# A change to a kernel

A Trainium2 kernel in raw Bass for eight cores. Each change is traced through the code before it is run; then its result is given, and at the end why.

## The inputs

From the reference program:

~~~python
D_MODEL = 1024
BATCH = 4
SEQ = 4096
DEPTH = 1
N_META = 16
CONV_WIDTH = D_MODEL
CONV_KERNEL = 31
POOL_WIDTH = D_MODEL
POOL_WINDOWS = (2, 4, 8, 16)
N_POOL_GROUPS = len(POOL_WINDOWS)
POOL_GROUP_DIM = POOL_WIDTH // N_POOL_GROUPS
N_BRANCHES = 2
D_FF = int(math.ceil(8 * D_MODEL / 3 / 256) * 256)
D_IN = 2 * CONV_WIDTH + POOL_WIDTH + N_BRANCHES * D_MODEL
RMS_EPS = 1e-6
LN_EPS = 1e-5
kernel_name = "hybrid_conv_pool_gated_encoder_block"
def setup_inputs(seed: int = 0) -> dict:
    key = jax.random.key(seed)
    ks = jax.random.split(key, 24)
    f32 = jnp.float32
    L, D = DEPTH, D_MODEL
    def nrm(k, shape, fan_in):
        return jax.random.normal(k, shape, f32) * (fan_in ** -0.5)
    def gain(k, shape):
        return 1.0 + 0.05 * jax.random.normal(k, shape, f32)
    return {
        "x": jax.random.normal(ks[0], (BATCH, SEQ, D), f32),
        "meta_tokens": jax.random.normal(ks[1], (N_META, D), f32),
        "g_mix": gain(ks[2], (L, D)),
        "w_in": nrm(ks[3], (L, D, D_IN), D),
        "b_gate": 0.02 * jax.random.normal(ks[4], (L, N_BRANCHES * D), f32),
        "w_dw": nrm(ks[5], (L, CONV_KERNEL, CONV_WIDTH), CONV_KERNEL),
        "b_dw": 0.02 * jax.random.normal(ks[6], (L, CONV_WIDTH), f32),
        "ln_g": gain(ks[7], (L, CONV_WIDTH)),
        "ln_b": 0.02 * jax.random.normal(ks[8], (L, CONV_WIDTH), f32),
        "w_conv_out": nrm(ks[9], (L, CONV_WIDTH, D), CONV_WIDTH),
        "w_pool": nrm(ks[10], (L, N_POOL_GROUPS, POOL_GROUP_DIM, POOL_GROUP_DIM), POOL_GROUP_DIM),
        "pool_scale": gain(ks[11], (L, POOL_WIDTH)),
        "w_pool_out": nrm(ks[12], (L, POOL_WIDTH, D), POOL_WIDTH),
        "w_o": nrm(ks[13], (L, D, D), D),
        "g_ffn": gain(ks[14], (L, D)),
        "w_ffn_gate": nrm(ks[15], (L, D, D_FF), D),
        "w_ffn_up": nrm(ks[16], (L, D, D_FF), D),
        "w_ffn_down": nrm(ks[17], (L, D_FF, D), D_FF),
        "g_final": gain(ks[18], (D,)),
    }
~~~

## The kernel

This version passes the check below.

~~~python
import collections
import numpy as np
import ml_dtypes
import concourse.bass as bass
import concourse.mybir as mybir
from concourse.bass_utils import run_bass_kernel_spmd
F32 = mybir.dt.float32
BF16 = mybir.dt.bfloat16
ALU = mybir.AluOpType
AF = mybir.ActivationFunctionType
D = 1024
KC = 8
SEQ = 4096
BATCH = 4
NMETA = 16
DFF = 2816
NFC = DFF // 128
NCORES = 8
TOK = 2048
TT = 512
NB = TOK // TT
HALO = 15
NPC = 5
PW = 416
EXT = NPC * PW
HE = EXT // 2
HP = PW // 2
NG = 16
KW = 31
WINS = (2, 4, 8, 16)
RMS_EPS = 1e-6
LN_EPS = 1e-5
NSLOT = 9
PIECES = ((0, 160), (160, 256), (416, 320), (736, 416), (1152, 448), (1600, 480))
NX = len(PIECES)
RW = TOK // 2 + 12
RWP = 1040
THIRDS = ((0, 672), (672, 672), (1344, 704))
S_W = 720
GRAN = 32
QSTRIDE = 1 << 22
PSUM_BASE = 1 << 21
(PC_BGA, PC_BGB, PC_PSC, PC_GMIX, PC_GFFN, PC_GFIN) = range(0, 48, 8)
PC_BDW, PC_LNG, PC_LNB = 48, 64, 80
PC_COLS = 96
class Prod:
    def __init__(self, sem):
        self.sem = sem
        self.count = 0
class Rec(Prod):
    def __init__(self, name, sem, is_pe=False):
        super().__init__(sem)
        self.name = name
        self.is_pe = is_pe
        self.ops = []
        self.waited = {}
class Sched:
    def __init__(self):
        self.bases = {}
        self.lw = {}
        self.rd = {}
        self.gcache = {}
    def gran(self, ap):
        name = ap.tensor.name
        if name not in self.bases:
            return ()
        key = (name, ap.offset, tuple(ap.ap), str(ap.dtype))
        g = self.gcache.get(key)
        if g is not None:
            return g
        base, row = self.bases[name]
        esz = mybir.dt.size(ap.dtype)
        prow, pcnt = [int(v) for v in list(ap.ap)[0]]
        p0 = (int(ap.offset) * esz) // row
        off = (int(ap.offset) * esz) % row
        pstep = max(1, prow * esz // row)
        quads = range(p0 // 32, (p0 + (pcnt - 1) * pstep) // 32 + 1)
        dims = [(int(s), int(c)) for (s, c) in list(ap.ap)[1:]] or [(1, 1)]
        ls, lc = dims[-1]
        span = ((lc - 1) * abs(ls) + 1) * esz
        offs = [off]
        for (s, c) in dims[:-1]:
            if s == 0 or c == 1:
                continue
            offs = [o + i * s * esz for o in offs for i in range(c)]
        gs = set()
        for o in offs:
            lo = (base + o) // GRAN
            hi = (base + o + span - 1) // GRAN + 1
            for q in quads:
                gs.update(range(lo + q * QSTRIDE, hi + q * QSTRIDE))
        g = frozenset(gs)
        self.gcache[key] = g
        return g
    def _deps(self, rg, wg, prod, val):
        deps = {}
        def upd(p, v):
            if deps.get(p, 0) < v:
                deps[p] = v
        lw, rd = self.lw, self.rd
        for g in rg:
            w = lw.get(g)
            if w is not None:
                upd(*w)
        for g in wg:
            w = lw.get(g)
            if w is not None:
                upd(*w)
            r = rd.get(g)
            if r:
                for p, v in r.items():
                    upd(p, v)
        for g in rg:
            r = rd.get(g)
            if r is None:
                rd[g] = {prod: val}
            else:
                r[prod] = val
        for g in wg:
            lw[g] = (prod, val)
            rd[g] = None
        return deps
    def _waits(self, rec, deps):
        for p, v in deps.items():
            if p is rec:
                if rec.is_pe:
                    continue
                assert v <= rec.count, "self-dependency on unsignaled op"
            if rec.waited.get(p, 0) >= v:
                continue
            rec.waited[p] = v
            rec.ops.append(("wait", p.sem, v))
    def _sets(self, reads, writes, xr, xw):
        rg = set(xr)
        for a in reads:
            rg.update(self.gran(a))
        wg = set(xw)
        for a in writes:
            wg.update(self.gran(a))
        return rg, wg
    def op(self, rec, fn, reads, writes, signal=True):
        rg, wg = self._sets(reads, writes, (), ())
        deps = self._deps(rg, wg, rec, rec.count + 1)
        self._waits(rec, deps)
        rec.ops.append(("ins", fn, signal))
        if signal:
            rec.count += 1
    def dma(self, rec, dsem, out_ap, in_ap, xr=(), xw=(), val=None):
        rg, wg = self._sets([in_ap], [out_ap], xr, xw)
        if val is None:
            val = dsem.count + 16
        deps = self._deps(rg, wg, dsem, val)
        if deps.get(dsem) == val:
            del deps[dsem]
        self._waits(rec, deps)
        rec.ops.append(("dma", out_ap, in_ap, dsem.sem))
        dsem.count += 16
    def wait_prod(self, rec, prod, val=None):
        val = prod.count if val is None else val
        if val > 0 and rec.waited.get(prod, 0) < val:
            rec.waited[prod] = val
            rec.ops.append(("wait", prod.sem, val))
def replay(e, rec):
    for o in rec.ops:
        if o[0] == "wait":
            e.wait_ge(o[1], o[2])
        elif o[0] == "ins":
            r = o[1](e)
            if o[2]:
                r.then_inc(rec.sem, 1)
        else:
            e.dma_start(out=o[1], in_=o[2]).then_inc(o[3], 16)
def build_nc():
    nc = bass.Bass("TRN2", target_bir_lowering=False)
    S = Sched()
    def din(name, shape, dt=F32):
        return nc.dram_tensor(name, list(shape), dt, kind="ExternalInput")
    xp_d = din("xp", [128, KC * EXT])
    xr_d = din("xr", [NB, 128, KC * TT])
    w_in = din("w_in", [40, 128, 1024])
    w_co = din("w_conv_out", [8, 128, 1024])
    w_pl = din("w_pool", [4, 128, 512])
    w_po = din("w_pool_out", [8, 128, 1024])
    w_o = din("w_o", [8, 128, 1024])
    w_fg = din("w_ffn_gate", [NFC, 128, 1024])
    w_fu = din("w_ffn_up", [NFC, 128, 1024])
    w_fd = din("w_ffn_down", [8, 128, NFC * 128])
    pc_d = din("pc", [128, PC_COLS])
    ic_d = din("invc", [128, 32])
    em_d = din("emask", [128, 32], BF16)
    wd_d = din("wdw", [128, NG * 32])
    pm_d = din("pmask", [128, 128])
    out_d = nc.dram_tensor("out", [NB, 128, KC * TT], F32, kind="ExternalOutput")
    h1_d = nc.dram_tensor("h1d", [NB, 128, KC * TT], F32, kind="Internal")
    a_d = nc.dram_tensor("ad", [KC, 128, 2, HE], BF16, kind="Internal")
    base0 = (nc.sbuf_base + 63) // 64 * 64
    top = nc.sbuf_top
    cur = [base0]
    uid = [0]
    def at(name, shape, dt, off):
        uid[0] += 1
        t = nc.alloc_sbuf_tensor_at(f"{name}", list(shape), dt, offset=off)
        row = int(np.prod(shape[1:])) * mybir.dt.size(dt)
        assert off + row <= top, (name, off + row, top)
        S.bases[t.name] = (off, row)
        return t
    def reserve(nbytes):
        off = cur[0]
        cur[0] += (nbytes + 63) // 64 * 64
        assert cur[0] <= top, (cur[0], top)
        return off
    def alloc(name, shape, dt):
        return at(name, shape, dt, reserve(int(np.prod(shape[1:])) * mybir.dt.size(dt)))
    pc = alloc("pc_s", [128, PC_COLS], F32)
    ones = alloc("ones_s", [128, 128], F32)
    invc = alloc("invc_s", [128, 32], F32)
    emask = alloc("emask_s", [128, 32], BF16)
    eps = alloc("eps_s", [128, 2], F32)
    tmp8 = alloc("tmp8", [128, 8], F32)
    oA = reserve(KC * EXT * 2)
    oB = reserve(KC * EXT * 4)
    oM = reserve(KC * TOK * 2)
    oW = reserve(16384)
    oS = reserve(NSLOT * 2048)
    NZT = 21
    oZ = reserve(NZT * 2048)
    uT = at("uT", [128, KC, 2, HE], BF16, oA)
    psb = [at(f"psb{c}", [128, EXT], F32, oB + c * EXT * 4) for c in range(KC)]
    sqx = at("sqx", [128, KC, EXT], F32, oB)
    mT = at("mT", [128, KC, 2, TOK // 2], BF16, oM)
    slot = [at(f"wslot{i}", [128, 1024], BF16, oS + i * 2048) for i in range(NSLOT)]
    slotf = [at(f"wslotf{i}", [128, 512], F32, oS + i * 2048) for i in range(NSLOT)]
    def dof(g, h):
        return oB + (g // 2) * EXT * 4 + (2 * (g % 2) + h) * 2048
    d_sb = [[at(f"d{g}_{h}", [128, TT], F32, dof(g, h)) for h in range(2)] for g in range(NG)]
    actX = [[at(f"ax{g}_{h}", [128, TT], BF16, dof(g, h)) for h in range(2)] for g in range(NG)]
    actT = [[at(f"act{c}_{b}", [128, TT], BF16, dof(2 * c + b % 2, b // 2) + 1024) for b in range(NB)]
            for c in range(KC)]
    mrg = [[at(f"mrg{c}_{b}", [128, TT], BF16, dof(2 * c + b % 2, b // 2)) for b in range(NB)]
           for c in range(KC)]
    acc_s = at("acc_s", [128, TOK // 2], F32, oW)
    acc_q = at("acc_q", [128, TOK // 2], F32, oW + 4096)
    wdw = at("wdw_s", [128, NG, 32], F32, oW + 8192)
    pmask = at("pmask_s", [128, 128], F32, oW + 10240)
    weff = at("weff", [128, KC, 1024], BF16, oW)
    xoffs = [oM, oM + 160 * 32, oM + 416 * 32, oZ, oZ + 416 * 32, oW]
    xb = [at(f"xb{i}", [128, KC, n], F32, o) for i, ((_, n), o) in enumerate(zip(PIECES, xoffs))]
    z = oZ
    rep = [at(f"rep{i}", [128, 4, RWP], BF16, z + i * 4 * RWP * 2) for i in range(2)]
    z += 2 * 4 * RWP * 2
    cw = [at(f"cw{i}", [128, 4, 4, 32], BF16, z + i * 1024) for i in range(4)]
    z += 4096
    dsq = [at(f"dsq{i}", [128, TT], F32, z + i * 2048) for i in range(2)]
    z += 4096
    sg = [at(f"sg{i}", [128, PW], F32, z + i * PW * 4) for i in range(2)]
    z += 2 * PW * 4
    aT = [at(f"aT{i}", [128, 2, HE], BF16, z + i * EXT * 2) for i in range(2)]
    z += 2 * EXT * 2
    s1 = at("s1", [128, S_W], F32, z)
    s2 = at("s2", [128, S_W], F32, z + S_W * 4)
    z += 2 * S_W * 4
    assert z <= oZ + NZT * 2048, (z - oZ, NZT * 2048)
    zt = [at(f"zt{i}", [128, TT], F32, oZ + i * 2048) for i in range(NZT)]
    h1b = [at("h1b0", [128, KC, TT], F32, oM), at("h1b1", [128, KC, TT], F32, oM + 16384),
           at("h1b2", [128, KC, TT], F32, oZ + 16384), at("h1b3", [128, KC, TT], F32, oW)]
    sq1 = [at(f"sq1_{i}", [128, TT], F32, oZ + i * 2048) for i in range(3)]
    ac1 = [at(f"ac1_{i}", [128, TT], F32, oZ + 6144 + i * 2048) for i in range(2)]
    sgf = [at(f"sgf{i}", [128, TT], F32, oZ + 10240 + i * 2048) for i in range(3)]
    vT = at("vT", [128, KC, TOK], BF16, oA)
    foff = [oM + i * 4096 for i in range(8)] + [oW + i * 4096 for i in range(4)] + \
           [oB + i * 4096 for i in range(10)]
    fT = [at(f"fT{j}", [128, TOK], BF16, foff[j]) for j in range(NFC)]
    FDB = NFC * 128 * 2
    fdoff = [oB + 40960 + i * FDB for i in range(4)] + [oZ + 16384 + i * FDB for i in range(4)]
    assert fdoff[3] + FDB <= oM and fdoff[7] + FDB <= oZ + NZT * 2048 + 2048
    wfd = [at(f"wfd{c}", [128, NFC, 128], BF16, fdoff[c]) for c in range(KC)]
    h2b = [at("h2b0", [128, KC, TT], F32, oA), at("h2b1", [128, KC, TT], F32, oA + 16384),
           at("h2b2", [128, KC, TT], F32, oS)]
    psum = []
    for i in range(8):
        t = nc.alloc_psum_tensor(f"ps{i}", [128, 512], F32)
        S.bases[t.name] = (PSUM_BASE * GRAN + i * 2048, 2048)
        psum.append(t)
    ring = [0]
    def nb():
        b = ring[0]
        ring[0] = (b + 1) % 6
        return psum[b]
    def sem(name):
        return nc.alloc_semaphore(name)
    PE = Rec("pe", sem("s_pe"), is_pe=True)
    ACT = Rec("act", sem("s_act"))
    DVE = Rec("dve", sem("s_dve"))
    POOL = Rec("pool", sem("s_pool"))
    SP = Rec("sp", sem("s_sp"))
    def dsem(name):
        return Prod(sem(name))
    cst = dsem("d_const")
    pcs = dsem("d_pc")
    wds = dsem("d_wdw")
    pms = dsem("d_pmask")
    slot_sem = [dsem(f"d_slot{i}") for i in range(NSLOT)]
    x_sem = [dsem(f"d_x{i}") for i in range(NX)]
    rep_sem = [dsem(f"d_rep{i}") for i in range(2)]
    ad_sem = [dsem(f"d_ad{i}") for i in range(4)]
    rg_sem = [dsem(f"d_rg{i}") for i in range(2 * KC)]
    h1_sem = [dsem(f"d_h1{i}") for i in range(NB)]
    sp_sem = [dsem(f"d_sp{i}") for i in range(NB)]
    fd_sem = [dsem(f"d_fd{i}") for i in range(KC)]
    h2_sem = [dsem(f"d_h2{i}") for i in range(3)]
    out_sem = dsem("d_out")
    def mm(out, lhsT, rhs, start, stop, signal=None):
        S.op(PE, lambda e: e.matmul(out, lhsT=lhsT, rhs=rhs, start=start, stop=stop),
             [lhsT, rhs], [out], signal=stop if signal is None else signal)
    def act(out, in_, func, bias=None, scale=1.0):
        kw = {}
        reads = [in_]
        if bias is not None:
            kw["bias"] = bias
            reads.append(bias)
        if not isinstance(scale, float):
            reads.append(scale)
        S.op(ACT, lambda e: e.activation(out=out, in_=in_, func=func, scale=scale, **kw), reads, [out])
    def tt(eng, out, a, b, op):
        S.op(eng, lambda e: e.tensor_tensor(out=out, in0=a, in1=b, op=op), [a, b], [out])
    def ts(eng, out, a, s, op):
        S.op(eng, lambda e: e.tensor_scalar(out=out, in0=a, scalar1=s, scalar2=None, op0=op),
             [a] + ([] if isinstance(s, float) else [s]), [out])
    def stt(eng, out, a, s, b, op0, op1):
        S.op(eng, lambda e: e.scalar_tensor_tensor(out=out, in0=a, scalar=s, in1=b, op0=op0, op1=op1),
             [a, b] + ([] if isinstance(s, float) else [s]), [out])
    def pcc(col, c):
        return pc[:, col + c:col + c + 1]
    wl = []
    for c in range(KC):
        wl.append((f"pool{c}", w_in.ap()[16 + c], False))
    for c in range(KC):
        wl.append((f"val{c}", w_in.ap()[c], False))
        wl.append((f"gate{c}", w_in.ap()[8 + c], False))
    def wl_gate(n, c):
        wl.append((f"g{n}{c}", w_in.ap()[(24 if n == "A" else 32) + c], False))
    def wl_po(n):
        wl.append((f"po{n}", w_po.ap()[n], False))
    wl_gate("A", 0)
    wl_gate("A", 1)
    wl_gate("B", 0)
    for g in range(4):
        wl.append((f"wpl{g}", w_pl.ap()[g], True))
    wl_po(0)
    wl_po(1)
    wl_gate("B", 1)
    for n in range(2, KC):
        wl_po(n)
    for c in range(2, KC):
        wl_gate("A", c)
        wl.append((f"co{c - 2}", w_co.ap()[c - 2], False))
        wl_gate("B", c)
    wl.append(("co6", w_co.ap()[6], False))
    wl.append(("co7", w_co.ap()[7], False))
    for c in range(KC):
        wl.append((f"wo{c}", w_o.ap()[c], False))
    for j in range(NFC):
        wl.append((f"fg{j}", w_fg.ap()[j], False))
        wl.append((f"fu{j}", w_fu.ap()[j], False))
    free = collections.deque(range(NSLOT))
    wnext = [0]
    whome = {}
    def load_one():
        name, src, raw = wl[wnext[0]]
        wnext[0] += 1
        s = free.popleft()
        whome[name] = s
        dst = slotf[s][:] if raw else slot[s][:]
        S.dma(POOL, slot_sem[s], dst, src)
    def prefetch():
        while free and wnext[0] < len(wl):
            load_one()
    def w(name, k=None, n0=None, n1=None):
        s = whome[name]
        if k is None:
            return slot[s][:, n0:n1]
        return slot[s][:, k * 128:(k + 1) * 128]
    def release(*names):
        for n in names:
            free.append(whome.pop(n))
        prefetch()
    bg = collections.deque()
    def pump(n):
        for _ in range(n):
            if bg:
                bg.popleft()()
    def pump_until(done, key):
        while key not in done:
            bg.popleft()()
    def x_load(p):
        o, n = PIECES[p]
        S.dma(SP if p == 0 else POOL, x_sem[p], xb[p][:].rearrange("p k t -> p (k t)"), xp_d.ap()[:, KC * o:KC * (o + n)])
    x_load(0)
    S.dma(SP, pcs, pc[:], pc_d.ap())
    for (o, i_) in ((invc[:], ic_d.ap()), (emask[:], em_d.ap())):
        S.dma(SP, cst, o, i_, val=32)
    for p in range(NX):
        if p:
            x_load(p)
        if p < 4:
            load_one()
            load_one()
    prefetch()
    S.op(DVE, lambda e: e.memset(ones[:], 1.0 / D), [], [ones[:]])
    S.op(DVE, lambda e: e.memset(eps[:, 0:1], RMS_EPS), [], [eps[:, 0:1]])
    S.op(DVE, lambda e: e.memset(eps[:, 1:2], LN_EPS), [], [eps[:, 1:2]])
    e_rms, e_ln = eps[:, 0:1], eps[:, 1:2]
    act(tmp8[:, 0:1], e_rms, AF.Ln, bias=e_rms)
    def par(ap):
        return ap.rearrange("p (e x) -> p e x", e=2)
    def alt(ap):
        return ap.rearrange("p (x e) -> p e x", e=2)
    def s1_squares(p):
        o, n = PIECES[p]
        x = xb[p]
        sq = sqx[:, :, o:o + n]
        if p < 3:
            act(sq[:, 0:4, :], x[:, 0:4, :], AF.Square)
            tt(DVE, sq[:, 4:8, :], x[:, 4:8, :], x[:, 4:8, :], ALU.mult)
            tt(DVE, sq[:, 0:4, :], sq[:, 0:4, :], sq[:, 4:8, :], ALU.add)
            tt(DVE, sq[:, 0:2, :], sq[:, 0:2, :], sq[:, 2:4, :], ALU.add)
            tt(DVE, sq[:, 0, :], sq[:, 0, :], sq[:, 1, :], ALU.add)
            return
        eng = DVE if p == 3 else POOL
        for h in range(4):
            act(sq[:, 2 * h:2 * h + 2, :], x[:, 2 * h:2 * h + 2, :], AF.Square)
        tt(eng, sq[:, 0:2, :], sq[:, 0:2, :], sq[:, 2:4, :], ALU.add)
        tt(eng, sq[:, 4:6, :], sq[:, 4:6, :], sq[:, 6:8, :], ALU.add)
        tt(eng, sq[:, 0:2, :], sq[:, 0:2, :], sq[:, 4:6, :], ALU.add)
        tt(eng, sq[:, 0, :], sq[:, 0, :], sq[:, 1, :], ALU.add)
    def s1_norm(p):
        o, n = PIECES[p]
        st = psum[6][:, 0:n]
        mm(st, ones[:], sqx[:, 0, o:o + n], True, True)
        act(st, st, AF.Ln, bias=e_rms)
        act(psum[7][:, 0:n], st, AF.Exp, scale=-0.5)
        for k in range(KC):
            stt(DVE, uT[:, k, :, o // 2:(o + n) // 2], par(xb[p][:, k, :]), pcc(PC_GMIX, k), par(psum[7][:, 0:n]),
                ALU.mult, ALU.mult)
    def pool_tile(p, c):
        o, n = PIECES[p]
        b = nb()
        for k in range(KC):
            mm(par(b[:, 0:n]), w(f"pool{c}", k), uT[:, k, :, o // 2:(o + n) // 2], k == 0, k == KC - 1)
        act(alt(psb[c][:, o:o + n]), par(b[:, 0:n]), AF.Copy)
        if p == NX - 1:
            release(f"pool{c}")
    def tiles(ps, cs):
        for c in cs:
            for p in ps:
                pool_tile(p, c)
    s1_squares(0)
    s1_norm(0)
    s1_squares(1)
    tiles((0,), (0, 1))
    s1_norm(1)
    tiles((1,), (0, 1))
    s1_squares(2)
    tiles((0, 1), (2, 3))
    s1_norm(2)
    tiles((0, 1), (4, 5))
    s1_squares(3)
    tiles((2,), range(6))
    s1_squares(4)
    s1_norm(3)
    tiles((0, 1, 2), (6, 7))
    tiles((3,), range(2))
    s1_squares(5)
    s1_norm(4)
    tiles((3,), range(2, KC))
    tiles((4,), range(1))
    s1_norm(5)
    tiles((4,), range(1, KC))
    tiles((5,), range(KC))
    S.dma(SP, wds, wdw[:].rearrange("p g n -> p (g n)"), wd_d.ap())
    S.dma(SP, pms, pmask[:], pm_d.ap())
    win_done = set()
    def windows(c):
        g = c // 2
        wd = WINS[g]
        out = []
        for ti, (t0, n) in enumerate(THIRDS):
            lo = t0 + HALO - wd // 2
            width = n + wd - 1
            step, tgl = 1, 0
            src = psb[c][:, lo:lo + width]
            while step < wd:
                nw = width - step
                dst = (s1, s2)[tgl][:, 0:nw]
                out.append(lambda dst=dst, a=src[:, 0:nw], b=src[:, step:step + nw]:
                           tt(DVE, dst, a, b, ALU.add))
                src, width = dst, nw
                step *= 2
                tgl ^= 1
            assert width == n
            def fin(src=src, t0=t0, n=n, ti=ti):
                stt(DVE, mT[:, c, :, t0 // 2:(t0 + n) // 2], alt(src), 1.0 / wd,
                    alt(psb[c][:, HALO + t0:HALO + t0 + n]), ALU.mult, ALU.subtract)
                if ti == 2:
                    tt(DVE, tmp8[:], src[:, n - 8:n], invc[:, g * 8:(g + 1) * 8], ALU.mult)
                    tt(DVE, mT[:, c, :, TOK // 2 - 4:TOK // 2], alt(tmp8[:]),
                       alt(psb[c][:, HALO + TOK - 8:HALO + TOK]), ALU.subtract)
                    win_done.add(c)
            out.append(fin)
        return out
    for c in range(KC):
        bg.extend(windows(c))
    def build_cw(g):
        o = cw[g % 4][:].rearrange("p j q (m e) -> p (j q) m e", e=2)
        i0 = emask[:].rearrange("p (m e) -> p m e", e=2).unsqueeze(1).to_broadcast([128, 16, 16, 2])
        ws = wdw[:, g, :]
        i1 = ws.rearrange("p (n e) -> p n e", e=2).unsqueeze(2).to_broadcast([128, 16, 16, 2])
        S.op(POOL, lambda e: e.tensor_tensor(out=o, in0=i0, in1=i1, op=ALU.mult), [emask[:], ws], [cw[g % 4][:]])
    def vg(c):
        for p in range(NPC):
            sl = slice(p * HP, (p + 1) * HP)
            bv, bg_ = nb(), nb()
            for k in range(KC):
                mm(par(bg_[:, 0:PW]), w(f"gate{c}", k), uT[:, k, :, sl], k == 0, k == KC - 1)
            for k in range(KC):
                mm(par(bv[:, 0:PW]), w(f"val{c}", k), uT[:, k, :, sl], k == 0, k == KC - 1)
            s_ = sg[p % 2][:]
            act(s_, bg_[:, 0:PW], AF.Sigmoid)
            tt(DVE, aT[c % 2][:, :, sl], par(bv[:, 0:PW]), par(s_), ALU.mult)
            if p == 2:
                a_out(c, 0, 3 * HP)
            pump(2)
        a_out(c, 3 * HP, HE)
        release(f"gate{c}", f"val{c}")
    def a_out(c, lo, hi):
        h = 0 if lo == 0 else 1
        S.dma(SP, ad_sem[2 * (c % 2) + h], a_d.ap()[c][:, :, lo:hi], aT[c % 2][:, :, lo:hi], xw=[("ad", c, h)])
    def im2col(c):
        for h in range(2):
            S.wait_prod(SP, ad_sem[2 * (c % 2) + h], 16 * (c // 2 + 1))
        for i in range(2):
            tot = rep_sem[i].count + 16 * 8
            for j in range(4):
                for r in range(2):
                    src = bass.AP(a_d, (128 * c + 64 * i + 16 * j) * EXT + HE * r, [[EXT, 16], [1, 4], [1, RW]])
                    S.dma(SP, rep_sem[i], rep[i][r::2, j, 0:RW], src, val=tot)
    def conv(c):
        pump_until(win_done, c)
        for g in (2 * c, 2 * c + 1):
            for h in range(2):
                ps = nb()
                for q in range(4):
                    for j in range(4):
                        o = ps[32 * j:32 * j + 32, :]
                        lt = cw[g % 4][:, j, q, :]
                        x0 = h * TT + 4 * q
                        r_ = rep[g % 2][:, j, x0:x0 + TT]
                        S.op(PE, lambda e, o=o, lt=lt, r_=r_, q=q, j=j: e.matmul(
                            o, lhsT=lt, rhs=r_, start=(q == 0), stop=(q == 3), tile_position=(0, 32 * j)),
                            [lt, r_], [o], signal=(q == 3 and j == 3))
                bd = pc[:, PC_BDW + g:PC_BDW + g + 1]
                act(d_sb[g][h][:], ps[:], AF.Identity, bias=bd)
                tok = slice(h * TT, (h + 1) * TT)
                dq = acc_q[:, tok] if g == 0 else dsq[h][:]
                act(dq, ps[:], AF.Square, bias=bd)
                if g == 1:
                    tt(DVE, acc_s[:, tok], d_sb[0][h][:], d_sb[1][h][:], ALU.add)
                elif g > 1:
                    tt(DVE, acc_s[:, tok], acc_s[:, tok], d_sb[g][h][:], ALU.add)
                if g > 0:
                    tt(POOL, acc_q[:, tok], acc_q[:, tok], dq, ALU.add)
                pump(1)
            if g + 4 < NG:
                build_cw(g + 4)
    for g in range(4):
        build_cw(g)
    vg(0)
    im2col(0)
    vg(1)
    for c in range(2, KC):
        vg(c)
        conv(c - 2)
        im2col(c - 1)
    zfree = collections.deque(range(NZT))
    def ztile():
        return zfree.popleft()
    def tile_mm(wname, rhs, weff_c=None):
        b = nb()
        for k in range(KC):
            lhsT = w(wname, k) if weff_c is None else weff[:, k, weff_c * 128:(weff_c + 1) * 128]
            mm(b[:], lhsT, rhs(k), k == 0, k == KC - 1)
        return b
    def u_rhs(b):
        x0 = (HALO + b % 2) // 2 + (b // 2) * TT
        return lambda k: uT[:, k, 1 - b % 2, x0:x0 + TT]
    sA = {}
    t2 = {}
    def A(c, b):
        ps = tile_mm(f"gA{c}", u_rhs(b))
        i = sA[c, b] = ztile()
        act(zt[i][:], ps[:], AF.Sigmoid, bias=pcc(PC_BGA, c))
    def Bm(c, b):
        ps = tile_mm(f"gB{c}", u_rhs(b))
        i = t2[c, b] = ztile()
        act(zt[i][:], ps[:], AF.Sigmoid, bias=pcc(PC_BGB, c))
    def P(c, b):
        ps = tile_mm(None, lambda k: mT[:, k, b % 2, (b // 2) * TT:(b // 2 + 1) * TT], weff_c=c)
        i = t2[c, b]
        tt(DVE, zt[i][:], ps[:], zt[i][:], ALU.mult)
    ln_done = set()
    def C(c, b):
        ps = tile_mm(f"co{c}", lambda k: actT[k][b][:])
        i, j = sA.pop((c, b)), t2.pop((c, b))
        tt(DVE, zt[i][:], ps[:], zt[i][:], ALU.mult)
        tt(DVE, mrg[c][b][:], zt[i][:], zt[j][:], ALU.add)
        zfree.append(i)
        zfree.append(j)
    zfree = collections.deque(list(range(13, NZT)) + list(range(13)))
    for b in range(NB):
        A(0, b)
        pump(2)
    release("gA0")
    conv(6)
    im2col(7)
    for b in range(NB):
        A(1, b)
        pump(2)
    release("gA1")
    conv(7)
    pump(len(bg))
    lnm = {}
    def ln_stat(h):
        tok = slice(h * TT, (h + 1) * TT)
        pm, pq = (psum[6], psum[7]) if h else (nb(), nb())
        mm(pm[:], pmask[:], acc_s[:, tok], True, True)
        mm(pq[:], pmask[:], acc_q[:, tok], True, True)
        ids = (ztile(),) if h else (ztile(), ztile())
        mean = zt[ids[0]][:]
        var = acc_q[:, tok] if h else zt[ids[1]][:]
        rstd = psum[7][:] if h else var
        act(var, pm[:], AF.Square)
        act(mean, pm[:], AF.Copy)
        tt(DVE, var, pq[:], var, ALU.subtract)
        lnm[h] = (var, mean, rstd, ids)
    def ln_rstd(h):
        var, _, rstd, _ = lnm[h]
        act(var, var, AF.Ln, bias=e_ln)
        act(rstd, var, AF.Exp, scale=-0.5)
    def ln_steps(h):
        _, mean, rstd, ids = lnm[h]
        out = []
        for g in range(NG):
            def step(g=g):
                d = d_sb[g][h][:]
                if h == 0:
                    tt(DVE, d, d, mean, ALU.subtract)
                    d1, m1 = d_sb[g][1][:], lnm[1][1]
                    tt(POOL, d1, d1, m1, ALU.subtract)
                tt(DVE, d, d, rstd, ALU.mult)
                ln_done.add((g, h))
            out.append(step)
        last = out.pop()
        out.append(lambda: (last(), zfree.extend(ids)))
        return out
    def silu(h, c0, c1):
        for c in range(c0, c1):
            rs = rg_sem[h * KC + c]
            for g in (2 * c, 2 * c + 1):
                pump_until(ln_done, (g, h))
                act(actX[g][h][:], d_sb[g][h][:], AF.Silu, bias=pc[:, PC_LNB + g:PC_LNB + g + 1],
                    scale=pc[:, PC_LNG + g:PC_LNG + g + 1])
            for g in (2 * c, 2 * c + 1):
                r0 = 64 * (g % 2)
                for e in range(2):
                    S.dma(SP, rs, actT[c][2 * h + e][r0:r0 + 64, :], actX[g][h][e::2, :], val=64)
    def wps(g, km):
        return slot[whome[f"wpl{g}"]][:, km * 512:km * 512 + 256]
    def wps_scale(g):
        for km in range(2):
            src = slotf[whome[f"wpl{g}"]][:, km * 256:(km + 1) * 256]
            ts(POOL, wps(g, km), src, pcc(PC_PSC, 2 * g + km), ALU.mult)
    def fold(g):
        for ki in range(2):
            for h in range(2):
                ps = nb()
                for km in range(2):
                    mm(ps[:], wps(g, km)[:, ki * 128:(ki + 1) * 128],
                       w(f"po{2 * g + km}", None, h * 512, (h + 1) * 512), km == 0, km == 1)
                act(weff[:, 2 * g + ki, h * 512:(h + 1) * 512], ps[:], AF.Copy)
        release(f"wpl{g}", f"po{2 * g}", f"po{2 * g + 1}")
    for g in range(4):
        wps_scale(g)
    Bm(0, 0)
    Bm(0, 1)
    for h in range(2):
        ln_stat(h)
    Bm(0, 2)
    for h in range(2):
        ln_rstd(h)
        bg.extend(ln_steps(h))
    Bm(0, 3)
    release("gB0")
    def B1(b):
        while not zfree:
            pump(1)
        Bm(1, b)
        pump(2)
    fold(0)
    pump(2)
    B1(0)
    B1(1)
    fold(1)
    pump(2)
    B1(2)
    fold(2)
    pump(2)
    B1(3)
    release("gB1")
    fold(3)
    for b in range(NB):
        P(0, b)
        pump(1)
    silu(0, 0, 4)
    for b in range(NB):
        P(1, b)
        pump(1)
    silu(0, 4, 8)
    for b in range(3):
        A(2, b)
        pump(2)
    for c in range(2, KC):
        for b in range(NB):
            if c > 2:
                A(c, b)
            while not zfree:
                pump(1)
            Bm(c, b)
            P(c, b)
            if c == 2 and b < 2:
                silu(1, 4 * b, 4 * b + 4)
            C(c - 2, b)
            if c == 2 and b == 0:
                A(2, 3)
            pump(2)
        release(f"gA{c}", f"co{c - 2}", f"gB{c}")
    for b in range(NB):
        C(6, b)
    release("co6")
    def x_res(eng, b):
        S.dma(eng, h1_sem[b], h1b[b][:].rearrange("p k t -> p (k t)"), xr_d.ap()[b])
    x_res(POOL, 0)
    for b in range(NB):
        C(7, b)
    release("co7")
    S.wait_prod(SP, slot_sem[whome["wo7"]])
    for b in (1, 2, 3):
        x_res(SP, b)
    def sumsq(src, n, c, eng, w_=TT):
        a = ac1[n % 2][:, 0:w_]
        if c == 0:
            act(a, src, AF.Square)
        else:
            q = sq1[c % 3][:, 0:w_]
            act(q, src, AF.Square)
            tt(eng, a, a, q, ALU.add)
    def rms_stat(n, w_=TT, last=None):
        mm(psum[6][:, 0:w_], ones[:], ac1[n % 2][:, 0:w_], True, last is None)
        if last is not None:
            mm(psum[6][:, 0:w_], ones[:], last, False, True)
        t = sq1[0][:, 0:w_]
        act(t, psum[6][:, 0:w_], AF.Ln, bias=e_rms)
        act(psum[7][:, 0:w_], t, AF.Exp, scale=-0.5)
    def v_norm(b, c):
        h = h1b[b]
        stt(DVE, vT[:, c, b * TT:(b + 1) * TT], h[:, c, :], pcc(PC_GFFN, c), psum[7][:], ALU.mult, ALU.mult)
        if c < KC - 1:
            return
        S.dma(SP, sp_sem[b], h1_d.ap()[b], h[:].rearrange("p k t -> p (k t)"))
    for b in range(NB):
        for c in range(KC):
            ps = nb()
            for k in range(KC):
                mm(ps[:], w(f"wo{c}", k), mrg[k][b][:], k == 0, k == KC - 1)
            h = h1b[b][:, c, :]
            tt(DVE, h, ps[:], h, ALU.add)
            sumsq(h, b, c, POOL)
            if b == NB - 1:
                release(f"wo{c}")
            if b > 1:
                v_norm(b - 2, c)
            if c == KC - 1 and b > 0:
                rms_stat(b - 1)
    def gu(j, b):
        tok = slice(b * TT, (b + 1) * TT)
        pg, pu = nb(), nb()
        for k in range(KC):
            mm(pg[:], w(f"fg{j}", k), vT[:, k, tok], k == 0, k == KC - 1)
        for k in range(KC):
            mm(pu[:], w(f"fu{j}", k), vT[:, k, tok], k == 0, k == KC - 1)
        s_ = sgf[(j * NB + b) % 3][:]
        act(s_, pg[:], AF.Silu)
        tt(DVE, fT[j][:, tok], pu[:], s_, ALU.mult)
    for c in range(KC):
        v_norm(2, c)
    for j in range(2):
        for b in range(2):
            gu(j, b)
    rms_stat(3)
    for c in range(KC):
        v_norm(3, c)
    gu(0, 2)
    gu(1, 2)
    gu(0, 3)
    release("fg0", "fu0")
    gu(1, 3)
    release("fg1", "fu1")
    for j in range(2, NFC):
        for b in range(NB):
            gu(j, b)
        release(f"fg{j}", f"fu{j}")
        if j < 2 + KC:
            c = j - 2
            S.dma(POOL, fd_sem[c], wfd[c][:].rearrange("p j m -> p (j m)"), w_fd.ap()[c])
    def h2_load(b):
        q = b % 3
        S.wait_prod(SP, sp_sem[b])
        S.dma(SP, h2_sem[q], h2b[q][:].rearrange("p k t -> p (k t)"), h1_d.ap()[b])
    for b in range(3):
        h2_load(b)
    def out_norm(b, o, w_):
        h = h2b[b % 3]
        for c in range(KC):
            x = h[:, c, o:o + w_]
            stt(DVE, x, x, pcc(PC_GFIN, c), psum[7][:, 0:w_], ALU.mult, ALU.mult)
            if w_ < TT and c % 2:
                S.dma(SP, out_sem, out_d.ap()[b].rearrange("p (k t) -> p k t", k=KC)[:, c - 1:c + 1, o:o + w_],
                      h[:, c - 1:c + 1, o:o + w_])
        if w_ == TT:
            S.dma(SP, out_sem, out_d.ap()[b], h[:].rearrange("p k t -> p (k t)"))
    parts = [(0, 0, TT), (1, 0, TT), (2, 0, TT), (3, 0, 256), (3, 256, 256)]
    for n, (b, o, w_) in enumerate(parts):
        for c in range(KC):
            ps = nb()
            for j in range(NFC):
                mm(ps[:, 0:w_], wfd[c][:, j, :], fT[j][:, b * TT + o:b * TT + o + w_], j == 0, j == NFC - 1)
            x = h2b[b % 3][:, c, o:o + w_]
            tt(DVE, x, ps[:, 0:w_], x, ALU.add)
            if n == 4 and c == KC - 1:
                act(sq1[c % 3][:, 0:w_], x, AF.Square)
            else:
                sumsq(x, n, c, DVE, w_)
            if c == 1 and n > 0:
                pb, po, pw_ = parts[n - 1]
                rms_stat(n - 1, pw_)
                out_norm(pb, po, pw_)
                if n == 1:
                    h2_load(3)
    rms_stat(4, 256, sq1[(KC - 1) % 3][:, 0:256])
    out_norm(3, 256, 256)
    S.wait_prod(SP, out_sem)
    assert wnext[0] == len(wl) and not bg
    with nc.Block() as block:
        @block.tensor
        def _(e):
            replay(e, PE)
        @block.scalar
        def _(e):
            replay(e, ACT)
        @block.vector
        def _(e):
            replay(e, DVE)
        @block.gpsimd
        def _(e):
            replay(e, POOL)
        @block.sync
        def _(e):
            replay(e, SP)
    return nc
def _cols(wm, n):
    k = wm.shape[0] // 128
    return np.ascontiguousarray(wm.reshape(k, 128, n, 128).transpose(2, 1, 0, 3)).reshape(n, 128, k * 128)
def _host_inputs(inputs):
    f32 = np.float32
    x = np.asarray(inputs["x"], f32)
    meta = np.asarray(inputs["meta_tokens"], f32)
    def arr(name):
        return np.asarray(inputs[name], f32)[0]
    def fm(v):
        return np.asarray(v, f32).reshape(KC, 128).T
    pc = np.zeros((128, PC_COLS), f32)
    bg = arr("b_gate")
    for col, v in ((PC_BGA, bg[:D]), (PC_BGB, bg[D:]), (PC_PSC, arr("pool_scale")), (PC_GMIX, arr("g_mix")),
                   (PC_GFFN, arr("g_ffn")), (PC_GFIN, np.asarray(inputs["g_final"], f32))):
        pc[:, col:col + 8] = fm(v)
    for col, v in ((PC_BDW, arr("b_dw")), (PC_LNG, arr("ln_g")), (PC_LNB, arr("ln_b"))):
        pc[:, col:col + NG] = np.repeat(v.reshape(NG, 64), 2, 1).T
    zero = np.zeros((1, D), f32)
    wdw = arr("w_dw")
    taps = np.stack([np.concatenate([wdw, zero], 0), np.concatenate([zero, wdw], 0)], 0)
    wdw_t = taps.reshape(2, 4, 8, NG, 4, 16).transpose(5, 2, 3, 4, 1, 0).reshape(128, NG * 32)
    emask = np.zeros((128, 32), ml_dtypes.bfloat16)
    emask[np.arange(128)[:, None], 2 * (np.arange(128) // 8)[:, None] + np.arange(2)[None, :]] = 1
    pmask = np.zeros((128, 128), f32)
    pmask[0::2, 0::2] = 1.0 / D
    pmask[1::2, 1::2] = 1.0 / D
    T = SEQ + NMETA
    w_pool = arr("w_pool")
    shared = {
        "w_in": _cols(arr("w_in"), 40),
        "w_conv_out": _cols(arr("w_conv_out"), 8),
        "w_pool": np.ascontiguousarray(
            w_pool.transpose(0, 2, 1).reshape(4, 2, 128, 256).transpose(0, 2, 1, 3)).reshape(4, 128, 512),
        "w_pool_out": np.ascontiguousarray(arr("w_pool_out")).reshape(8, 128, 1024),
        "w_o": _cols(arr("w_o"), 8),
        "w_ffn_gate": _cols(arr("w_ffn_gate"), NFC),
        "w_ffn_up": _cols(arr("w_ffn_up"), NFC),
        "w_ffn_down": _cols(arr("w_ffn_down"), 8),
        "pc": pc, "emask": emask, "pmask": pmask, "wdw": np.ascontiguousarray(wdw_t),
    }
    maps = []
    for core in range(NCORES):
        b, half = core // 2, core % 2
        xe = np.zeros((EXT, D), f32)
        if half == 0:
            xe[0:HALO] = meta[NMETA - HALO:NMETA]
            xe[HALO:] = x[b, 0:EXT - HALO]
        else:
            xe[0:HALO + TOK] = x[b, TOK - HALO:SEQ]
        invc = np.zeros((128, 32), f32)
        for g, w in enumerate(WINS):
            left = w // 2
            right = w - 1 - left
            for jj in range(8):
                if half == 0:
                    cnt = w
                else:
                    t = T - 8 + jj
                    cnt = min(t + right + 1, T) - max(t - left, 0)
                invc[:, g * 8 + jj] = 1.0 / cnt
        m = dict(shared)
        m["xp"] = np.concatenate(
            [xe[o:o + n].reshape(n // 2, 2, KC, 128).transpose(3, 2, 1, 0).reshape(128, KC * n) for o, n in PIECES], 1)
        m["xr"] = np.ascontiguousarray(
            xe[HALO:HALO + TOK].reshape(2, TT, 2, KC, 128).transpose(0, 2, 4, 3, 1)).reshape(NB, 128, KC * TT)
        m["invc"] = invc
        maps.append(m)
    return maps
def _gather(results, core):
    o = np.asarray(results[core]["out"]).reshape(2, 2, 128, KC, TT)
    return o.transpose(0, 4, 1, 3, 2).reshape(TOK, D)
_NC_CACHE = {}
def kernel(**inputs):
    maps = _host_inputs(inputs)
    if "nc" not in _NC_CACHE:
        _NC_CACHE["nc"] = build_nc()
    nc = _NC_CACHE["nc"]
    res = run_bass_kernel_spmd(nc, maps, core_ids=list(range(NCORES)))
    out = np.empty((BATCH, SEQ, D), np.float32)
    for core in range(NCORES):
        b, half = core // 2, core % 2
        out[b, half * TOK:(half + 1) * TOK] = _gather(res.results, core)
    return out
~~~

## The check

Each version is built for the chip and then run in the instruction-level simulator with its race detector on. The run must end, and the outputs must be finite and agree with the reference within bounds. A version can fail by a data race, a semaphore race, a deadlock, NaN or inf, wrong values, a read of memory that it has not written, or a refusal by the build. The simulator fills memory that was never written with NaN and refuses most reads of bytes that still belong to an earlier tile.

## Change 1, to the kernel above

~~~diff
--- before.py
+++ after.py
@@ -1,6 +1,5 @@
 import collections
 import numpy as np
-import ml_dtypes
 import concourse.bass as bass
 import concourse.mybir as mybir
 from concourse.bass_utils import run_bass_kernel_spmd
@@ -35,8 +34,8 @@
 NX = len(PIECES)
 RW = TOK // 2 + 12
 RWP = 1040
-THIRDS = ((0, 672), (672, 672), (1344, 704))
-S_W = 720
+HALVES = ((0, 1024), (1024, 1024))
+S_W = 1040
 GRAN = 32
 QSTRIDE = 1 << 22
 PSUM_BASE = 1 << 21
@@ -187,8 +186,7 @@
     w_fd = din("w_ffn_down", [8, 128, NFC * 128])
     pc_d = din("pc", [128, PC_COLS])
     ic_d = din("invc", [128, 32])
-    em_d = din("emask", [128, 32], BF16)
-    wd_d = din("wdw", [128, NG * 32])
+    cw_d = din("cw", [NG, 128, 512])
     pm_d = din("pmask", [128, 128])
     out_d = nc.dram_tensor("out", [NB, 128, KC * TT], F32, kind="ExternalOutput")
     h1_d = nc.dram_tensor("h1d", [NB, 128, KC * TT], F32, kind="Internal")
@@ -214,7 +212,6 @@
     pc = alloc("pc_s", [128, PC_COLS], F32)
     ones = alloc("ones_s", [128, 128], F32)
     invc = alloc("invc_s", [128, 32], F32)
-    emask = alloc("emask_s", [128, 32], BF16)
     eps = alloc("eps_s", [128, 2], F32)
     tmp8 = alloc("tmp8", [128, 8], F32)
     oA = reserve(KC * EXT * 2)
@@ -232,7 +229,7 @@
     slotf = [at(f"wslotf{i}", [128, 512], F32, oS + i * 2048) for i in range(NSLOT)]
     def dof(g, h):
         return oB + (g // 2) * EXT * 4 + (2 * (g % 2) + h) * 2048
-    d_sb = [[at(f"d{g}_{h}", [128, TT], F32, dof(g, h)) for h in range(2)] for g in range(NG)]
+    d_sb = [at(f"d{g}", [128, 2 * TT], F32, dof(g, 0)) for g in range(NG)]
     actX = [[at(f"ax{g}_{h}", [128, TT], BF16, dof(g, h)) for h in range(2)] for g in range(NG)]
     actT = [[at(f"act{c}_{b}", [128, TT], BF16, dof(2 * c + b % 2, b // 2) + 1024) for b in range(NB)]
             for c in range(KC)]
@@ -240,17 +237,15 @@
            for c in range(KC)]
     acc_s = at("acc_s", [128, TOK // 2], F32, oW)
     acc_q = at("acc_q", [128, TOK // 2], F32, oW + 4096)
-    wdw = at("wdw_s", [128, NG, 32], F32, oW + 8192)
-    pmask = at("pmask_s", [128, 128], F32, oW + 10240)
+    pmask = at("pmask_s", [128, 128], F32, oW + 8192)
+    cw = [at(f"cw{i}", [128, 4, 4, 32], BF16, oW + 8704 + i * 1024) for i in range(3)]
     weff = at("weff", [128, KC, 1024], BF16, oW)
     xoffs = [oM, oM + 160 * 32, oM + 416 * 32, oZ, oZ + 416 * 32, oW]
     xb = [at(f"xb{i}", [128, KC, n], F32, o) for i, ((_, n), o) in enumerate(zip(PIECES, xoffs))]
     z = oZ
     rep = [at(f"rep{i}", [128, 4, RWP], BF16, z + i * 4 * RWP * 2) for i in range(2)]
     z += 2 * 4 * RWP * 2
-    cw = [at(f"cw{i}", [128, 4, 4, 32], BF16, z + i * 1024) for i in range(4)]
-    z += 4096
-    dsq = [at(f"dsq{i}", [128, TT], F32, z + i * 2048) for i in range(2)]
+    dsq = [at("dsq0", [128, 2 * TT], F32, z), at("dsq1", [128, 2 * TT], F32, oW + 11776)]
     z += 4096
     sg = [at(f"sg{i}", [128, PW], F32, z + i * PW * 4) for i in range(2)]
     z += 2 * PW * 4
@@ -297,7 +292,7 @@
         return Prod(sem(name))
     cst = dsem("d_const")
     pcs = dsem("d_pc")
-    wds = dsem("d_wdw")
+    cw_sem = [dsem(f"d_cw{i}") for i in range(3)]
     pms = dsem("d_pmask")
     slot_sem = [dsem(f"d_slot{i}") for i in range(NSLOT)]
     x_sem = [dsem(f"d_x{i}") for i in range(NX)]
@@ -326,6 +321,8 @@
     def ts(eng, out, a, s, op):
         S.op(eng, lambda e: e.tensor_scalar(out=out, in0=a, scalar1=s, scalar2=None, op0=op),
              [a] + ([] if isinstance(s, float) else [s]), [out])
+    def ts2(eng, out, a, s, s2_, op0, op1):
+        S.op(eng, lambda e: e.tensor_scalar(out=out, in0=a, scalar1=s, scalar2=s2_, op0=op0, op1=op1), [a, s], [out])
     def stt(eng, out, a, s, b, op0, op1):
         S.op(eng, lambda e: e.scalar_tensor_tensor(out=out, in0=a, scalar=s, in1=b, op0=op0, op1=op1),
              [a, b] + ([] if isinstance(s, float) else [s]), [out])
@@ -397,8 +394,7 @@
         S.dma(SP if p == 0 else POOL, x_sem[p], xb[p][:].rearrange("p k t -> p (k t)"), xp_d.ap()[:, KC * o:KC * (o + n)])
     x_load(0)
     S.dma(SP, pcs, pc[:], pc_d.ap())
-    for (o, i_) in ((invc[:], ic_d.ap()), (emask[:], em_d.ap())):
-        S.dma(SP, cst, o, i_, val=32)
+    S.dma(SP, cst, invc[:], ic_d.ap())
     for p in range(NX):
         if p:
             x_load(p)
@@ -454,6 +450,40 @@
         for c in cs:
             for p in ps:
                 pool_tile(p, c)
+    win_done = set()
+    def windows(c, ti):
+        g = c // 2
+        wd = WINS[g]
+        out = []
+        t0, n = HALVES[ti]
+        lo = t0 + HALO - wd // 2
+        width = n + wd - 1
+        step, tgl = 1, 0
+        src = psb[c][:, lo:lo + width]
+        m = mT[:, c, :, t0 // 2:(t0 + n) // 2]
+        own = alt(psb[c][:, HALO + t0:HALO + t0 + n])
+        if wd == 2:
+            out.append(lambda: (tt(DVE, m, alt(src[:, 0:n]), own, ALU.subtract),
+                                win_done.add(c) if ti else None))
+            return out
+        while step < wd:
+            nw = width - step
+            dst = (s1, s2)[tgl][:, 0:nw]
+            out.append(lambda dst=dst, a=src[:, 0:nw], b=src[:, step:step + nw]:
+                       tt(DVE, dst, a, b, ALU.add))
+            src, width = dst, nw
+            step *= 2
+            tgl ^= 1
+        assert width == n
+        def fin(src=src):
+            stt(DVE, m, alt(src), 1.0 / wd, own, ALU.mult, ALU.subtract)
+            if ti:
+                tt(DVE, tmp8[:], src[:, n - 8:n], invc[:, g * 8:(g + 1) * 8], ALU.mult)
+                tt(DVE, mT[:, c, :, TOK // 2 - 4:TOK // 2], alt(tmp8[:]),
+                   alt(psb[c][:, HALO + TOK - 8:HALO + TOK]), ALU.subtract)
+                win_done.add(c)
+        out.append(fin)
+        return out
     s1_squares(0)
     s1_norm(0)
     s1_squares(1)
@@ -475,47 +505,19 @@
     tiles((3,), range(2, KC))
     tiles((4,), range(1))
     s1_norm(5)
-    tiles((4,), range(1, KC))
-    tiles((5,), range(KC))
-    S.dma(SP, wds, wdw[:].rearrange("p g n -> p (g n)"), wd_d.ap())
+    for c in range(KC):
+        bg.extend(windows(c, 0))
+    for c in range(1, KC):
+        pool_tile(4, c)
+        pump(1)
+    for c in range(KC):
+        pool_tile(5, c)
+        pump(1)
     S.dma(SP, pms, pmask[:], pm_d.ap())
-    win_done = set()
-    def windows(c):
-        g = c // 2
-        wd = WINS[g]
-        out = []
-        for ti, (t0, n) in enumerate(THIRDS):
-            lo = t0 + HALO - wd // 2
-            width = n + wd - 1
-            step, tgl = 1, 0
-            src = psb[c][:, lo:lo + width]
-            while step < wd:
-                nw = width - step
-                dst = (s1, s2)[tgl][:, 0:nw]
-                out.append(lambda dst=dst, a=src[:, 0:nw], b=src[:, step:step + nw]:
-                           tt(DVE, dst, a, b, ALU.add))
-                src, width = dst, nw
-                step *= 2
-                tgl ^= 1
-            assert width == n
-            def fin(src=src, t0=t0, n=n, ti=ti):
-                stt(DVE, mT[:, c, :, t0 // 2:(t0 + n) // 2], alt(src), 1.0 / wd,
-                    alt(psb[c][:, HALO + t0:HALO + t0 + n]), ALU.mult, ALU.subtract)
-                if ti == 2:
-                    tt(DVE, tmp8[:], src[:, n - 8:n], invc[:, g * 8:(g + 1) * 8], ALU.mult)
-                    tt(DVE, mT[:, c, :, TOK // 2 - 4:TOK // 2], alt(tmp8[:]),
-                       alt(psb[c][:, HALO + TOK - 8:HALO + TOK]), ALU.subtract)
-                    win_done.add(c)
-            out.append(fin)
-        return out
     for c in range(KC):
-        bg.extend(windows(c))
-    def build_cw(g):
-        o = cw[g % 4][:].rearrange("p j q (m e) -> p (j q) m e", e=2)
-        i0 = emask[:].rearrange("p (m e) -> p m e", e=2).unsqueeze(1).to_broadcast([128, 16, 16, 2])
-        ws = wdw[:, g, :]
-        i1 = ws.rearrange("p (n e) -> p n e", e=2).unsqueeze(2).to_broadcast([128, 16, 16, 2])
-        S.op(POOL, lambda e: e.tensor_tensor(out=o, in0=i0, in1=i1, op=ALU.mult), [emask[:], ws], [cw[g % 4][:]])
+        bg.extend(windows(c, 1))
+    def load_cw(g):
+        S.dma(POOL, cw_sem[g % 3], cw[g % 3][:].rearrange("p j q m -> p (j q m)"), cw_d.ap()[g])
     def vg(c):
         for p in range(NPC):
             sl = slice(p * HP, (p + 1) * HP)
@@ -552,30 +554,30 @@
                 for q in range(4):
                     for j in range(4):
                         o = ps[32 * j:32 * j + 32, :]
-                        lt = cw[g % 4][:, j, q, :]
+                        lt = cw[g % 3][:, j, q, :]
                         x0 = h * TT + 4 * q
                         r_ = rep[g % 2][:, j, x0:x0 + TT]
                         S.op(PE, lambda e, o=o, lt=lt, r_=r_, q=q, j=j: e.matmul(
                             o, lhsT=lt, rhs=r_, start=(q == 0), stop=(q == 3), tile_position=(0, 32 * j)),
                             [lt, r_], [o], signal=(q == 3 and j == 3))
                 bd = pc[:, PC_BDW + g:PC_BDW + g + 1]
-                act(d_sb[g][h][:], ps[:], AF.Identity, bias=bd)
+                act(d_sb[g][:, h * TT:(h + 1) * TT], ps[:], AF.Identity, bias=bd)
                 tok = slice(h * TT, (h + 1) * TT)
-                dq = acc_q[:, tok] if g == 0 else dsq[h][:]
+                dq = acc_q[:, tok] if g == 0 else dsq[g % 2][:, tok]
                 act(dq, ps[:], AF.Square, bias=bd)
-                if g == 1:
-                    tt(DVE, acc_s[:, tok], d_sb[0][h][:], d_sb[1][h][:], ALU.add)
-                elif g > 1:
-                    tt(DVE, acc_s[:, tok], acc_s[:, tok], d_sb[g][h][:], ALU.add)
-                if g > 0:
-                    tt(POOL, acc_q[:, tok], acc_q[:, tok], dq, ALU.add)
-                pump(1)
-            if g + 4 < NG:
-                build_cw(g + 4)
-    for g in range(4):
-        build_cw(g)
+            if g == 1:
+                tt(DVE, acc_s[:], d_sb[0][:], d_sb[1][:], ALU.add)
+            elif g > 1:
+                tt(DVE, acc_s[:], acc_s[:], d_sb[g][:], ALU.add)
+            if g > 0:
+                tt(DVE, acc_q[:], acc_q[:], dsq[g % 2][:], ALU.add)
+            pump(2)
+            if g + 3 < NG:
+                load_cw(g + 3)
     vg(0)
     im2col(0)
+    for g in range(3):
+        load_cw(g)
     vg(1)
     for c in range(2, KC):
         vg(c)
@@ -651,11 +653,8 @@
         out = []
         for g in range(NG):
             def step(g=g):
-                d = d_sb[g][h][:]
-                if h == 0:
-                    tt(DVE, d, d, mean, ALU.subtract)
-                    d1, m1 = d_sb[g][1][:], lnm[1][1]
-                    tt(POOL, d1, d1, m1, ALU.subtract)
+                d = d_sb[g][:, h * TT:(h + 1) * TT]
+                tt(DVE, d, d, mean, ALU.subtract)
                 tt(DVE, d, d, rstd, ALU.mult)
                 ln_done.add((g, h))
             out.append(step)
@@ -667,7 +666,7 @@
             rs = rg_sem[h * KC + c]
             for g in (2 * c, 2 * c + 1):
                 pump_until(ln_done, (g, h))
-                act(actX[g][h][:], d_sb[g][h][:], AF.Silu, bias=pc[:, PC_LNB + g:PC_LNB + g + 1],
+                act(actX[g][h][:], d_sb[g][:, h * TT:(h + 1) * TT], AF.Silu, bias=pc[:, PC_LNB + g:PC_LNB + g + 1],
                     scale=pc[:, PC_LNG + g:PC_LNG + g + 1])
             for g in (2 * c, 2 * c + 1):
                 r0 = 64 * (g % 2)
@@ -678,7 +677,10 @@
     def wps_scale(g):
         for km in range(2):
             src = slotf[whome[f"wpl{g}"]][:, km * 256:(km + 1) * 256]
-            ts(POOL, wps(g, km), src, pcc(PC_PSC, 2 * g + km), ALU.mult)
+            if WINS[g] == 2:
+                ts2(POOL, wps(g, km), src, pcc(PC_PSC, 2 * g + km), 0.5, ALU.mult, ALU.mult)
+            else:
+                ts(POOL, wps(g, km), src, pcc(PC_PSC, 2 * g + km), ALU.mult)
     def fold(g):
         for ki in range(2):
             for h in range(2):
@@ -897,9 +899,10 @@
     zero = np.zeros((1, D), f32)
     wdw = arr("w_dw")
     taps = np.stack([np.concatenate([wdw, zero], 0), np.concatenate([zero, wdw], 0)], 0)
-    wdw_t = taps.reshape(2, 4, 8, NG, 4, 16).transpose(5, 2, 3, 4, 1, 0).reshape(128, NG * 32)
-    emask = np.zeros((128, 32), ml_dtypes.bfloat16)
-    emask[np.arange(128)[:, None], 2 * (np.arange(128) // 8)[:, None] + np.arange(2)[None, :]] = 1
+    vals = taps.reshape(2, 4, 8, NG, 4, 16).transpose(3, 5, 2, 4, 1, 0)
+    cw = np.zeros((NG, 16, 8, 4, 4, 16, 2), f32)
+    for i in range(16):
+        cw[:, i, :, :, :, i, :] = vals[:, i]
     pmask = np.zeros((128, 128), f32)
     pmask[0::2, 0::2] = 1.0 / D
     pmask[1::2, 1::2] = 1.0 / D
@@ -915,7 +918,7 @@
         "w_ffn_gate": _cols(arr("w_ffn_gate"), NFC),
         "w_ffn_up": _cols(arr("w_ffn_up"), NFC),
         "w_ffn_down": _cols(arr("w_ffn_down"), 8),
-        "pc": pc, "emask": emask, "pmask": pmask, "wdw": np.ascontiguousarray(wdw_t),
+        "pc": pc, "pmask": pmask, "cw": cw.reshape(NG, 128, 512),
     }
     maps = []
     for core in range(NCORES):
~~~

### Trace

1. Hunks in order.
- The `ml_dtypes` import, `emask`, `wdw`, `wds` and `build_cw` go.
- `THIRDS` becomes `HALVES`; `S_W` 720 to 1040 grows `s1`, `s2`.
- New DRAM input `cw` [16,128,512] fp32.
- `d_sb[g]` becomes one [128,1024] tensor at `dof(g, 0)`.
- `pmask` at oW+8192, three `cw` at oW+8704, `dsq0` in Z, `dsq1` at oW+11776.
- `cw_sem` (3) added; `ts2` added; `cst` carries one DMA.
- `windows(c, ti)` moves up, gains a `wd == 2` shortcut, and first halves are pumped during pieces 4 and 5.
- `load_cw` is a POOL DMA.
- `conv` accumulates per g on DVE with `pump(2)`.
- `ln_steps` and `silu` use slices; the POOL subtract goes.
- `wps_scale` multiplies group 0 by 0.5.
- The host builds `cw`.

2. Space. Z: `rep` 2×8320 = 16640, `dsq0` 4096 (to 20736), `sg` 3328 (to 24064), `aT` 8320 (to 32384), `s1` 32384–36544, `s2` to 40704. The limit is 21×2048 = 43008, so the assert holds with 2304 bytes spare. W: `pmask` 8192–8704, `cw` 8704–11776, `dsq1` 11776–15872, below 16384. The reserves only lose `emask`.

3. Do the early windows overwrite x pieces still needed? `xb3` covers oZ+0–13312. `xb4` starts at oZ+13312 and holds 448×32 = 14336 bytes, ending at 27648, under `s1` at 32384. `mT` at oM overlays `xb0..2`, last read by `s1_norm(2)` on DVE; `S.op` adds that dependency. All are traced before the first pump.

4. Do first halves read unwritten `psb`? For wd=16: lo = 0+15−8 = 7, width 1039, columns 7–1045; `own` reads 15–1038. Pieces 0–3 cover 0–1151, and `tiles((3,), range(2, KC))` precedes the `bg.extend`. Second halves: lo = 1031, end 2070 ≤ 2080, queued after `pool_tile(5, c)`. The largest `nw` is 1038 ≤ 1040.

5. Queue order. First-half entries per c: 1,1,3,3,4,4,5,5 = 26; 7+8 = 15 are pumped early, stopping after three of c=5's four entries. The deque is FIFO, so each `s1`/`s2` chain completes before the next starts. `win_done.add(c)` fires only for ti=1, which lies behind ti=0 of every c, and `pump_until(win_done, c)` precedes the overwrite of `psb[c]` by `d_sb[2c]`, `d_sb[2c+1]` (8192 of 8320 bytes). `vg(0..2)` pump 30 entries before `conv(0)`; the 37 left run out in `vg(3)` and `conv(0)`, and `pump` tests `if bg`. The lambda for wd=2 captures `src`, `m`, `own` from a call that returns before `src` is rebound.

6. Is the wd=2 shortcut right? lo = t0+14, so `src[:, 0:n]` is p[t−1] and `own` is p[t]. The old value was (p[t−1]+p[t])/2 − p[t] = 0.5·(p[t−1] − p[t]). The new `m` holds p[t−1] − p[t]. In `fold(0)`, `wps(0, km)` multiplies into `weff[:, ki]` for k = 0, 1, the rows that contract with `mT[:, 0]`, `mT[:, 1]`; both km get 0.5, so the product is restored. The dropped tail fix: left=1, right=0, cnt = (t+1) − (t−1) = 2 at every tail token, so it changed nothing. For other groups `src[:, n - 8:n]` with n=1024 is tokens 2040–2047, matching `mT[..., 1020:1024]`.

7. `ts2` legality. All operands are SBUF, which suits GpSimd; the Trainium skill (PSUM — Partial Sum Buffer) bars GpSimd only from PSUM. It takes a [128,1] pointer and a float immediate through `scalar1`, `scalar2`, `op1`. For a pointer with an immediate on GpSimd the Trainium skill does not say, so the builder's acceptance stays a small open risk. The tracker lists `[a, s]` as reads. In place: km=0 writes bf16 bytes 0–512 from fp32 bytes 0–1024, km=1 writes 1024–1536 from 1024–2048; the write position trails the read, and the ranges are unchanged.

8. Host `cw`. `vals` has axes (g, i, t8, j, q, e). The assignment target `cw[:, i, :, :, :, i, :]` uses two scalar integers, shape (16,8,4,4,2), equal to `vals[:, i]`. Partition = 8i+t8, free = (j, q, m, e) = 512. The old `build_cw` gave wdw[p, g, (j q), e] × [m == p//8], the same values. The fp32 to bf16 cast needs GpSimd per the Trainium skill (DMA: Bandwidth & Descriptors), and `load_cw` issues on POOL.

9. `cw` slots and semaphores. Loads 0, 1, 2 go to slots 0, 1, 2, each sem to 16. These bytes overlay `xb5` (oW, 15360 bytes), read by ACT squares and DVE `s1_norm(5)`; `S.dma` makes POOL wait on both. After g=0, `load_cw(3)` takes slot 0: it waits for `cw_sem[0]` ≥ 16 and for the PE reads. Those reads are recorded at `rec.count + 1`, the value signalled by the `q == 3 and j == 3` matmul, and that page of the Trainium skill on TensorE (TensorE: Matmul & The Clock Gate) states matmuls end in program order. Middle: g=7 reads slot 1 at value 48, then loads g=10 to 64. Last: g=12 loads 15 into slot 0, value 96. Each sem has one DMA in flight, since the next waits for the former. All waits point to earlier traced work, so no cycle forms with the weight loads on POOL.

10. `cst`: one DMA, val 16, readers of `invc` wait for 16. The old `val=32` left with `emask`.

11. `conv` accumulation. g=0 writes both halves of `acc_q`; g=1 writes `dsq1` halves over `xb5` bytes (tracked), then DVE adds full width after both h. g=2 uses `dsq0`, over dead `xb4`. g=3 rewrites `dsq1` after waiting for DVE's read. The removed POOL adds take no unique wait with them, as dependencies come from addresses. `acc_s` and `acc_q` are written fully before the first full-width read.

12. Z tiles against `conv(6)`, `conv(7)`. `A(0, b)` takes zt13–16 (26624–34816), `A(1, b)` zt17–20. These overlay `sg`, `aT`, `s1`, `s2`. The `aT[1]` DMA read of `a_out(7)` is tracked, `im2col(7)` reads only DRAM, and the windows are drained by then (step 5). `dsq0` (16640–20736) and `rep` stay below zt13. `Bm(0, ·)` takes zt0 onward only after `conv(7)`.

13. Layer norm. h=0 steps touch only half 0; h=1 steps now subtract `mean` and multiply by `rstd` = psum[7], one PSUM input. `ids` are freed after the last step of each h, so mean1 lives until used. psum[7] is next written by `rms_stat`, after `silu(1, ...)` has pumped all steps. `weff` overwrites W in `fold`, after `ln_rstd(1)` reads `acc_q`, tracked.

14. Z tile supply. After `conv(7)` 13 are free; `Bm(0)` ×4 and `ln_stat` ×3 leave 6; `B1` ×4 leave 2. Pumps: 2+2+2+2+2+2+2 = 14, `P(0)` 4 more gives 18, so h=0's 16th step frees 2: 4 free. `A(2, 0..2)` leave 1; pumps reach 18+4+6 = 28. `Bm(2, 0)` takes the last, `C(0, 0)` frees 2, `A(2, 3)` takes 1. The counts never go negative.

15. Weighing. No fault was found in values, space or ordering. The riskiest new access is the `load_cw` write over `xb5` and over a slot PE is still reading, closed by the write dependencies in `S.dma` → `_deps`. The residual risk is the builder's handling of `ts2` on POOL. The version should pass.

Verdict before the run: it passes the check (chance of passing: 85 in 100).

### Result

The version passed the check. It also gave the right result on a Trainium2 chip.

## Why change 1 passed

A near version read memory that it had not written, or went out of bounds:

~~~text
RuntimeError: Attempt to read data for sbuf tensor dd0_77 (id: 40) accessed memory that's potentially conflicting with
  - d0_0_93 (line 200, 
~~~

From that version to this one:

~~~diff
--- before.py
+++ after.py
@@ -230,6 +230,5 @@
     def dof(g, h):
         return oB + (g // 2) * EXT * 4 + (2 * (g % 2) + h) * 2048
-    d2_sb = [at(f"dd{g}", [128, 2 * TT], F32, dof(g, 0)) for g in range(NG)]
-    d_sb = [[at(f"d{g}_{h}", [128, TT], F32, dof(g, h)) for h in range(2)] for g in range(NG)]
+    d_sb = [at(f"d{g}", [128, 2 * TT], F32, dof(g, 0)) for g in range(NG)]
     actX = [[at(f"ax{g}_{h}", [128, TT], BF16, dof(g, h)) for h in range(2)] for g in range(NG)]
     actT = [[at(f"act{c}_{b}", [128, TT], BF16, dof(2 * c + b % 2, b // 2) + 1024) for b in range(NB)]
@@ -563,12 +562,12 @@
                             [lt, r_], [o], signal=(q == 3 and j == 3))
                 bd = pc[:, PC_BDW + g:PC_BDW + g + 1]
-                act(d_sb[g][h][:], ps[:], AF.Identity, bias=bd)
+                act(d_sb[g][:, h * TT:(h + 1) * TT], ps[:], AF.Identity, bias=bd)
                 tok = slice(h * TT, (h + 1) * TT)
                 dq = acc_q[:, tok] if g == 0 else dsq[g % 2][:, tok]
                 act(dq, ps[:], AF.Square, bias=bd)
             if g == 1:
-                tt(DVE, acc_s[:], d2_sb[0][:], d2_sb[1][:], ALU.add)
+                tt(DVE, acc_s[:], d_sb[0][:], d_sb[1][:], ALU.add)
             elif g > 1:
-                tt(DVE, acc_s[:], acc_s[:], d2_sb[g][:], ALU.add)
+                tt(DVE, acc_s[:], acc_s[:], d_sb[g][:], ALU.add)
             if g > 0:
                 tt(DVE, acc_q[:], acc_q[:], dsq[g % 2][:], ALU.add)
@@ -655,5 +654,5 @@
         for g in range(NG):
             def step(g=g):
-                d = d_sb[g][h][:]
+                d = d_sb[g][:, h * TT:(h + 1) * TT]
                 tt(DVE, d, d, mean, ALU.subtract)
                 tt(DVE, d, d, rstd, ALU.mult)
@@ -668,5 +667,5 @@
             for g in (2 * c, 2 * c + 1):
                 pump_until(ln_done, (g, h))
-                act(actX[g][h][:], d_sb[g][h][:], AF.Silu, bias=pc[:, PC_LNB + g:PC_LNB + g + 1],
+                act(actX[g][h][:], d_sb[g][:, h * TT:(h + 1) * TT], AF.Silu, bias=pc[:, PC_LNB + g:PC_LNB + g + 1],
                     scale=pc[:, PC_LNG + g:PC_LNG + g + 1])
             for g in (2 * c, 2 * c + 1):
~~~

The riskiest place is the new full-width sum in `conv`, `tt(DVE, acc_s[:], d_sb[0][:], d_sb[1][:], ALU.add)`, which reads both halves of a group at once. It holds because of the single declaration `d_sb = [at(f"d{g}", [128, 2 * TT], F32, dof(g, 0)) ...]` and the write `act(d_sb[g][:, h * TT:(h + 1) * TT], ps[:], AF.Identity, bias=bd)`. For h = 0 and 1 that write fills all 4096 bytes under the name the add reads.

The near version laid `d2_sb` (`dd{g}`) over the same bytes as `d_sb[g][h]` (`d{g}_{h}`). ScalarE wrote through `d0_0` and `d0_1`, and nothing wrote through `dd0`. The first read of `dd0` is the `g == 1` add of `d2_sb[0][:]`, and the message names that pair: `dd0_77` read, in conflict with `d0_0_93`.

The deciding rule comes from the check and the message, not from a skill page: the simulator refuses most reads of bytes that were last written under another tensor.

Ordering was not the fault. `Sched.gran` works on addresses, so the add waited for those writes in both versions. The near version would likely give right values on a chip (not run).

The trace in hindsight. Steps 4 to 9 and 11 carried the pass, and their counts recompute. Step 5's "the 37 left" must be read as the count after the 15 early pumps: `vg(0..2)` take 30 of those 37, so only 7 remain at `conv(0)`, which takes 4 and leaves 3 to `vg(3)`. No step asked under which name the bytes of the full-width add are written: step 1 only records that `d_sb[g]` becomes one tensor, and step 11 checks `acc_s`, `acc_q` and `dsq`. Step 15 named `load_cw` as the riskiest access instead.

Step 12 is false in "These overlay `sg`, `aT`, `s1`, `s2`": `sg` spans 20736–24064, below zt13 at 26624, so only `aT`, `s1` and `s2` are overlaid.

The build and the chip run settle the doubt of step 7: `ts2` on POOL is accepted and gives right values.

To carry over. When per-half operations are merged into one wider read in a kernel that places tensors by hand at shared offsets, check that every byte of the wide read was last written through the same tensor name. An address-based dependency tracker orders the accesses but does not satisfy the simulator's ownership check.
